# A change to a kernel

A Trainium2 kernel in Tile for eight cores. Each change is traced through the code before it is run; then its result is given, and at the end why.

## The inputs

From the reference program:

~~~python
D_MODEL = 1024
BATCH = 1
SEQ = 512
DEPTH = 1
D_PLE = 256
M_HEADS = 4
M_QK = 128
M_V = 256
M_WIDTH = M_HEADS * M_V
M_CHUNK = 64
CONV_W = 4
A_HEADS = 8
A_DH = 64
A_WIDTH = A_HEADS * A_DH
IDX_HEADS = 8
IDX_DH = 64
TOPK_MAX = 256
Q_BLOCK = 128
REL_BUCKETS = 32
REL_MAX_DIST = 128
D_MIX = M_WIDTH + A_WIDTH
EPS = 1e-6
PROJ_SIZES = [
    M_HEADS * M_QK,
    M_HEADS * M_QK,
    M_WIDTH,
    M_WIDTH,
    M_WIDTH,
    2 * M_HEADS,
    A_WIDTH,
    A_WIDTH,
    A_WIDTH,
    A_WIDTH,
    IDX_HEADS * IDX_DH,
    IDX_DH,
    IDX_HEADS,
]
PROJ_TOTAL = int(sum(PROJ_SIZES))
SPLIT_POINTS = [int(v) for v in np.cumsum(PROJ_SIZES)[:-1]]
kernel_name = "hybrid_mlstm_dsa_parallel_heads"
_drawn_inputs = setup_float32
def setup_float32(seed: int = 0) -> dict:
    key = jax.random.key(0)
    ks = jax.random.split(key, 16)
    f32 = jnp.float32
    x = jax.random.normal(ks[0], (BATCH, SEQ, D_MODEL), f32)
    p = jax.random.normal(ks[1], (DEPTH, BATCH, SEQ, D_PLE), f32)
    w_in = jax.random.normal(ks[2], (DEPTH, D_MODEL, PROJ_TOTAL), f32) * D_MODEL ** -0.5
    i_bias = 0.1 * jax.random.normal(ks[3], (DEPTH, M_HEADS), f32)
    f_bias = jnp.linspace(3.0, 6.0, M_HEADS, dtype=f32)[None] + 0.1 * jax.random.normal(ks[4], (DEPTH, M_HEADS), f32)
    b_gate = jnp.concatenate([i_bias, f_bias], axis=-1)
    conv_w = jax.random.normal(ks[5], (DEPTH, CONV_W, 2 * M_HEADS * M_QK), f32) * CONV_W ** -0.5
    w_out = jax.random.normal(ks[6], (DEPTH, D_MIX, D_MODEL), f32) * D_MIX ** -0.5
    norm_in = 1.0 + 0.1 * jax.random.normal(ks[7], (DEPTH, D_MODEL), f32)
    m_norm = 1.0 + 0.1 * jax.random.normal(ks[8], (DEPTH, M_WIDTH), f32)
    rel_bias = 0.5 * jax.random.normal(ks[9], (REL_BUCKETS, A_HEADS), f32)
    w_ple = jax.random.normal(ks[10], (DEPTH, D_PLE, D_MODEL), f32) * D_PLE ** -0.5
    w_ple_gate = jax.random.normal(ks[11], (DEPTH, D_MODEL, D_MODEL), f32) * D_MODEL ** -0.5
    norm_final = 1.0 + 0.1 * jax.random.normal(ks[12], (D_MODEL,), f32)
    return {"x": x, "p": p, "w_in": w_in, "b_gate": b_gate, "conv_w": conv_w, "w_out": w_out,
            "norm_in": norm_in, "m_norm": m_norm, "rel_bias": rel_bias, "w_ple": w_ple,
            "w_ple_gate": w_ple_gate, "norm_final": norm_final}
def setup_float32(seed=0):
    import zlib
    import numpy as np
    out = dict(_drawn_inputs(seed))
    spreads = {}
    factors = {}
    for name, (base, spread) in spreads.items():
        noise = np.random.default_rng([zlib.crc32(name.encode()), seed]).standard_normal(out[name].shape)
        drawn = base * np.exp(spread * noise) if base else spread * noise
        out[name] = __import__('jax').numpy.asarray(drawn.astype(out[name].dtype))
    for name, factor in factors.items():
        out[name] = (out[name] * factor).astype(out[name].dtype)
    return out
def setup_inputs():
    return {k: jnp.asarray(v).astype(jnp.bfloat16) for k, v in setup_float32(0).items()}
~~~

## The kernel

This version passes the check below.

~~~python
import math
import numpy as np
from concourse import mybir
import concourse.bass as bass
from concourse.libnrt import PhysicalAddress, logical_to_physical_core_id
from concourse.replica_groups import get_cc_xor_peer_info
f32 = mybir.dt.float32
bf = mybir.dt.bfloat16
ALU = mybir.AluOpType
AF = mybir.ActivationFunctionType
AX = mybir.AxisListType
ET = mybir.EngineType
CORES = ("core_a", "core_b", "hbm")
EPS = 1e-6
BIG = 1e30
GRP = [list(range(8))]
def input_shard_spec():
    return {"p": (None, None, CORES, None), "x": (None, CORES, None), "m_norm": (None, CORES)}
def _bf16(a):
    import ml_dtypes
    return np.ascontiguousarray(a.astype(ml_dtypes.bfloat16))
def _constants():
    p = np.arange(128)
    rowsel = np.zeros((12, 4, 128))
    for i in range(4):
        for part in range(3):
            rowsel[part * 4 + i, i, :] = 1.0
    dist = np.maximum(511 - np.arange(1024), 0)
    lg = np.log(np.maximum(dist, 1).astype(np.float32) / np.float32(16))
    large = 16 + (lg / np.float32(math.log(8.0)) * np.float32(16)).astype(np.int32)
    bucket = np.where(dist < 16, dist, np.minimum(large, 31))
    onehot = (np.arange(32)[:, None] == bucket[None, 320:576]).astype(np.float64)
    onehot[31, :] -= 1.0
    half = p // 64
    t = p % 64
    mask = np.zeros((8, 128, 256))
    for c in range(8):
        s = half[:, None] * 256 + np.arange(256)[None, :]
        mask[c] = np.where(s <= (c * 64 + t)[:, None], 0.0, -BIG)
    return _bf16(onehot), _bf16(mask), _bf16(rowsel.reshape(12, 512))
def kernel(tc, ins, outs):
    nc = tc.nc
    V, S, G, T = nc.vector, nc.scalar, nc.gpsimd, nc.tensor
    oh_np, mask_np, rs_np = _constants()
    oh_d = nc.inline_tensor(oh_np, name="k_oh")
    mask_d = nc.inline_tensor(mask_np, name="k_mask")
    rs_d = nc.inline_tensor(rs_np, name="k_rs")
    win = ins["w_in"][0]
    x_d = ins["x"][0]
    with tc.sbuf_pool(name="sb", bufs=1) as sb, \
            tc.sbuf_pool(name="wk", bufs=2) as wk, \
            tc.psum_pool(name="ps", bufs=4) as ps, \
            tc.tile_pool(name="dr", bufs=1, space=bass.MemoryType.DRAM) as drp:
        def mm_tile(shape, dt=f32, name="mm"):
            return ps.tile(shape, dt, name=name, tag="mm", bufs=3)
        def ms_tile(shape, dt=f32, name="ms"):
            return ps.tile(shape, dt, name=name, tag="ms", bufs=1)
        def lg_tile(shape, dt=f32, name="lg"):
            return ps.tile(shape, dt, name=name, tag="lg", bufs=4)
        def st(shape, name, dt=bf):
            return sb.tile(shape, dt, name=name)
        def dma(out, in_):
            return nc.sync.dma_start(out=out, in_=in_)
        def wload(tile_ap, off, n, k0=0, k1=8):
            return dma(tile_ap, win[128 * k0:128 * k1, bass.ds(off, n)].rearrange("(k p) n -> p k n", p=128))
        ikr = st([128, 8, 64], "ikr")
        uT = st([128, 8, 512], "uT")
        uTv = uT[:].rearrange("p k (r t) -> p k r t", r=8)
        qr = st([128, 8, 64], "qr")
        kr = st([128, 9, 512], "kr")
        vr = st([128, 8, 4, 64], "vr")
        azr = st([128, 8, 64], "azr")
        hr = st([128, 8, 2, 64], "hr")
        mxr = st([1, 8, 64], "mxr")
        g8r = st([128, 9, 8], "g8r", f32)
        qkx = st([128, 2, 512], "qkx")
        evs = [st([128, 8, 256], "ev%d" % f) for f in range(2)]
        wrm = st([128, 512], "wrm")
        V.memset(wrm[:], 0.0)
        ones_b = st([128, 128], "ones_b")
        G.memset(ones_b[:], 1.0)
        ident_t = st([128, 128], "ident")
        G.affine_select(out=ident_t[:], in_=ones_b[:], pattern=[[-1, 128]], compare_op=ALU.is_equal, fill=0.0, base=0, channel_multiplier=1)
        ident = ident_t[:]
        def after(inst, dep):
            tc.add_manual_dep(inst.ins, dep.ins.name, mybir.DependencyInfo(mybir.DependencyClass.Sync, mybir.DependencyReason.DATA), reason="queue order")
        with tc.manual_schedule(engines={ET.PE, ET.Activation, ET.DVE, ET.Pool, ET.SP}), \
                tc.collective(replica_groups=GRP, shared_outs=[ikr[:], uT[:], qr[:], kr[:], vr[:], azr[:], hr[:], mxr[:], qkx[:], g8r[:]] + [e[:] for e in evs], sems=13) as cc:
            s_ik, s_u, s_q, s_k, s_v, s_z, s_h, s_m, s_x, s_l, s_g, *s_os = cc.sems
            local = nc.gpsimd.remote_dma_broadcast_local_sem_inc
            def bc(*a, **k):
                return cc.remote_dma_broadcast_einops(*a, local_sem=s_l, **k)
            def token():
                return G.memset(tokt[:], 0.0)
            pair_t = st([128, 2, 64], "pair_b")
            G.affine_select(out=pair_t[:], in_=ones_b[:].rearrange("p (a b) -> p a b", a=2), pattern=[[0, 2], [-1, 64]], compare_op=ALU.is_equal, fill=0.0, base=0, channel_multiplier=1)
            G.affine_select(out=pair_t[:], in_=pair_t[:], pattern=[[0, 2], [-1, 64]], compare_op=ALU.not_equal, fill=1.0, base=-64, channel_multiplier=1)
            pair = st([128, 128], "pair", f32)
            G.tensor_copy(pair[:], pair_t[:].rearrange("p a b -> p (a b)"))
            ceps1 = st([128, 1], "ceps1", f32)
            G.memset(ceps1[:], EPS)
            iqbd = st([128, 4, 2, 64], "iqbd")
            G.memset(iqbd[:], 0.0)
            V.memset(qr[:], 0.0)
            x2 = st([128, 512], "x2")
            dma(x2[:], x_d.rearrange("t (d f) -> d t f", d=2))
            gn8 = st([8, 128], "gn8")
            nc.sync.dma_start(out=gn8[:], in_=ins["norm_in"][0].rearrange("(k p) -> k p", p=128))
            wik = st([128, 8, 72], "wik")
            S.dma_start(out=wik[:], in_=win[:, 6664:6736].rearrange("(k p) n -> p k n", p=128))
            wiq = st([128, 8, 512], "wiq")
            for q in range(4):
                dma(wiq[:, 2 * q:2 * q + 2, :], win[256 * q:256 * q + 256, 6152:6664].rearrange("(k p) n -> p k n", p=128))
            pid = nc.sync.partition_id()
            head = pid // 2
            wif = st([128, 8, 8], "wif")
            dma(wif[:], win[:, 4096:4104].rearrange("(k p) n -> p k n", p=128))
            maskc = st([128, 256], "maskc")
            dma(maskc[:], mask_d[bass.ds(pid, 1), :, :].rearrange("a p f -> (a p) f"))
            oh = st([32, 256], "oh")
            dma(oh[:], oh_d[:, :])
            rb = st([32, 8], "rb")
            dma(rb[:], ins["rel_bias"][:, :])
            bg = st([128, 8], "bg")
            dma(bg[:], ins["b_gate"][0:1, :].to_broadcast([128, 8]))
            w2 = st([128, 8, 128], "w2")
            wload(w2[:, 0:4, 0:64], pid * 64 + 4104, 64, 0, 4)
            wload(w2[:, 0:4, 64:128], pid * 64 + 4616, 64, 0, 4)
            S.preload_act_table_set("natural_log_exp_and_others")
            tokt = st([128, 1], "tokt", f32)
            delta = pair_t[:, 0, :]
            gpid = nc.gpsimd.partition_id()
            ghead = gpid // 2
            Lx = st([128, 129], "Lx", f32)
            G.memset(Lx[:, 0:1], 3e38)
            mrg = st([128, 130], "mrg", f32)
            G.memset(mrg[:, 129:130], -0.1 * BIG)
            def warm(n):
                wp = mm_tile([128, 512], name="wp")
                for _ in range(n):
                    T.matmul(wp[:], lhsT=wrm[:, 0:128], rhs=wrm[:], start=True, stop=True)
            warm(5)
            tp = mm_tile([128, 4, 2, 64], bf, name="tp")
            for c in range(4):
                T.transpose(tp[:, c, :, :].rearrange("p a b -> p (a b)"), x2[:, 128 * c:128 * c + 128], ident)
            ssq = st([128, 1], "ssq", f32)
            sqj = st([128, 512], "sqj")
            S.activation(out=sqj[:], in_=x2[:], func=AF.Square, accum_out=ssq[:])
            gcp = mm_tile([128, 8], bf, name="gcp")
            T.transpose(gcp[:], gn8[:], ident[0:8, 0:8])
            gcol = st([128, 8], "gcol", f32)
            V.tensor_copy(gcol[:], gcp[:])
            xg = st([128, 8, 64], "xg")
            V.tensor_tensor(out=xg[:].rearrange("p (d c) t -> p c d t", d=2), in0=tp[:], in1=gcol[:].rearrange("p (d c) -> p c d", d=2).unsqueeze(3).broadcast_to([128, 4, 2, 64]), op=ALU.mult)
            ssp = ms_tile([128, 64], name="ssp")
            T.matmul(ssp[:], lhsT=ssq[:].broadcast_to([128, 128]), rhs=pair[:, 0:64], start=True, stop=True)
            rstd = st([128, 64], "rstd", f32)
            S.activation(out=rstd[:], in_=ssp[:], func=AF.Ln, scale=1.0 / 1024, bias=ceps1[:])
            S.activation(out=rstd[:], in_=rstd[:], func=AF.Exp, scale=-0.5)
            warm(3)
            uTo = st([128, 8, 64], "uTo")
            for hf in range(2):
                V.tensor_tensor(out=uTo[:, 4 * hf:4 * hf + 4, :], in0=xg[:, 4 * hf:4 * hf + 4, :], in1=rstd[:].unsqueeze(1).broadcast_to([128, 4, 64]), op=ALU.mult)
            ikp = mm_tile([128, 64], name="ikp")
            for k in range(8):
                for d in range(2):
                    T.matmul(ikp[64 * d:64 * d + 64, :], lhsT=wik[:, k, 0:64], rhs=uTo[:, k, :], start=k == 0, stop=k == 7)
            iko = st([128, 64], "iko")
            S.activation(out=iko[:], in_=ikp[:], func=AF.Copy)
            n_ik = bc(ikr[:], iko[:], remote_sem=s_ik, repeat="R p f -> S p R f")
            n_u = bc(uTv, uTo[:], remote_sem=s_u, repeat="R p k f -> S p k R f")
            tok_u = token()
            cc.wait_inc(s_ik, n_ik, acquire=[ikr[:]])
            cc.wait_inc(s_u, n_u, acquire=[uT[:]])
            iwp = ms_tile([128, 4], name="iwp")
            for k in range(8):
                for d in range(2):
                    T.matmul(iwp[64 * d:64 * d + 64, :], lhsT=uTo[:, k, :], rhs=wik[:, k, 64 + d::2], start=k == 0, stop=k == 7)
            iqp = mm_tile([128, 4, 64], name="iqp")
            for k in range(8):
                for j in range(4):
                    T.matmul(iqp[:, j, :], lhsT=wiq[:, k, 128 * j:128 * j + 128], rhs=uTo[:, k, :], start=k == 0 and j == 0, stop=k == 7, skip_group_check=True)
            gp = mm_tile([64, 8], name="gp")
            for k in range(8):
                T.matmul(gp[:], lhsT=uTo[:, k, :], rhs=wif[:, k, :], start=k == 0, stop=k == 7)
            iws = st([128, 4], "iws", f32)
            V.tensor_scalar(out=iws[:], in0=iwp[:], scalar1=float(64 ** -0.5 * 8 ** -0.5), scalar2=None, op0=ALU.mult)
            wsel = st([128, 4, 64], "wsel")
            V.tensor_tensor(out=wsel[:], in0=delta.unsqueeze(1).broadcast_to([128, 4, 64]), in1=iws[:].unsqueeze(2).broadcast_to([128, 4, 64]), op=ALU.mult)
            V.memset(evs[0][:], 0.0)
            S.activation(out=iqbd[0:64, :, 0, :], in_=iqp[0:64], func=AF.Copy)
            S.activation(out=iqbd[64:128, :, 1, :], in_=iqp[64:128], func=AF.Copy)
            g8o = st([64, 8], "g8o", f32)
            S.activation(out=g8o[:], in_=gp[:], func=AF.Copy)
            for arm in tc.SwitchCoreId([ET.Pool], n=128):
                par = arm.logical & 1
                n_g = bc(g8r[64 * par:64 * par + 64, 1 - par:9 - par, :], g8o[:], remote_sem=s_g, repeat="R p f -> S p R f")
            cc.wait_inc(s_g, n_g, acquire=[g8r[:]])
            after(wload(w2[:, 4:8, 0:64], pid * 64 + 4104, 64, 4, 8), tok_u)
            wload(w2[:, 4:8, 64:128], pid * 64 + 4616, 64, 4, 8)
            wv = st([128, 8, 192], "wv")
            for k0 in (0, 4):
                wload(wv[:, k0:k0 + 4, 0:128], pid * 128 + 1024, 128, k0, k0 + 4)
                wload(wv[:, k0:k0 + 4, 128:192], pid * 64 + 5128, 64, k0, k0 + 4)
            po = st([64, 256], "po")
            dma(po[:], ins["p"][0, 0])
            small = st([5, 128], "small")
            dma(small[0:4, :], ins["conv_w"][0][:, bass.ds(head * 128 + (pid % 2) * 512, 128)])
            dma(small[4:5, :], ins["m_norm"][:, :])
            rsl = st([12, 4, 128], "rsl")
            dma(rsl[:].rearrange("p a b -> p (a b)"), rs_d[:, :])
            wz = st([128, 8, 128], "wz")
            wload(wz[:], pid * 128 + 3072, 128)
            wqk = st([128, 8, 128], "wqk")
            wload(wqk[:], head * 128 + (pid % 2) * 512, 128)
            w3 = st([128, 8, 64], "w3")
            wload(w3[:], pid * 64 + 5640, 64)
            wo_ = st([128, 8, 128], "wo_")
            wload(wo_[:], pid * 128 + 2048, 128)
            bdr = drp.tile([8, 256], bf, name="bdr")
            bias = st([128, 4, 640], "bias")
            b0 = bdr[:]
            wple = st([128, 2, 1024], "wple")
            wout = st([128, 12, 1024], "wout")
            wg = st([128, 8, 1024], "wg")
            gfin = st([128, 512], "gfin")
            sel_t = st([128, 2, 2, 64], "sel")
            G.affine_select(out=sel_t[:], in_=ones_b[:].unsqueeze(1).broadcast_to([128, 2, 128]).rearrange("p j (a b) -> p j a b", a=2), pattern=[[-64, 2], [0, 2], [-1, 64]], compare_op=ALU.is_equal, fill=0.0, base=0, channel_multiplier=1)
            sel = sel_t[:].rearrange("p j a b -> p j (a b)")
            ones_f = st([128, 128], "ones_f", f32)
            G.memset(ones_f[:], 1.0)
            tri_t = st([128, 128], "tri", f32)
            G.affine_select(out=tri_t[:], in_=ones_f[:], pattern=[[1, 128]], compare_op=ALU.is_ge, fill=0.0, base=0, channel_multiplier=-1)
            zer = st([128, 512], "zer", f32)
            G.memset(zer[:], 0.0)
            swap_t = st([128, 128], "swap", f32)
            G.affine_select(out=swap_t[:], in_=zer[:, 0:128], pattern=[[-1, 128]], compare_op=ALU.not_equal, fill=1.0, base=64, channel_multiplier=1)
            G.affine_select(out=swap_t[:], in_=swap_t[:], pattern=[[-1, 128]], compare_op=ALU.not_equal, fill=1.0, base=-64, channel_multiplier=1)
            flip_t = st([128, 128], "flip")
            G.affine_select(out=flip_t[:], in_=zer[:, 0:128], pattern=[[1, 128]], compare_op=ALU.not_equal, fill=1.0, base=-63, channel_multiplier=1)
            G.affine_select(out=flip_t[:], in_=flip_t[:], pattern=[[1, 128]], compare_op=ALU.not_equal, fill=1.0, base=-191, channel_multiplier=1)
            flip, tri, swap = flip_t[:], tri_t[:], swap_t[:]
            mhalf = st([128, 1], "mhalf", f32)
            G.memset(mhalf[:], -0.5)
            pad = st([128, 515], "pad")
            G.memset(pad[:, 0:3], 0.0)
            qkscale = st([128, 1], "qkscale", f32)
            G.memset(qkscale[0:64], 0.125)
            G.memset(qkscale[64:128], 1.0)
            c1e18 = st([128, 1], "c1e18", f32)
            G.memset(c1e18[:], 1e-18)
            ceps = st([128, 1], "ceps", f32)
            G.memset(ceps[:], float(math.log(EPS)))
            k256 = st([1, 128], "k256")
            G.memset(k256[:], 256.0)
            G.memset(bias[:], 0.0)
            G.memset(evs[1][:], 0.0)
            rel = st([128, 4, 512], "rel")
            for j in range(4):
                qk = lg_tile([128, 512], name="qk")
                T.matmul(qk[:], lhsT=iqbd[:, j, :, :], rhs=ikr[:], start=True, stop=True)
                if j % 2 == 0:
                    S.activation(out=rel[:, j, :], in_=qk[:], func=AF.Relu)
                else:
                    V.tensor_scalar(out=rel[:, j, :], in0=qk[:], scalar1=0.0, scalar2=None, op0=ALU.max)
            scp = mm_tile([128, 256], name="scp")
            for j in range(4):
                for hf in range(2):
                    T.matmul(scp[64 * hf:64 * hf + 64, :], lhsT=wsel[:, j, :], rhs=rel[:, j, 256 * hf:256 * hf + 256], start=j == 0, stop=j == 3)
            sc0 = st([128, 256], "sc0", f32)
            V.tensor_tensor(out=sc0[:], in0=scp[:], in1=maskc[:], op=ALU.add)
            scw = st([128, 256], "scw", f32)
            marks = []
            def topk(r0, r1):
                for r in range(r0, r1):
                    src = sc0 if r == 0 else scw
                    marks.append(V.max(out=Lx[:, 1 + 8 * r:9 + 8 * r], in_=src[:]))
                    if r < 15:
                        V.match_replace(out=scw[:], in_to_replace=Lx[:, 1 + 8 * r:9 + 8 * r], in_values=src[:], imm_value=-3e38)
            topk(0, 6)
            bsb = st([8, 256], "bsb")
            bp = mm_tile([8, 256], name="bp")
            T.matmul(bp[:], lhsT=rb[:], rhs=oh[:], start=True, stop=True)
            S.activation(out=bsb[:], in_=bp[:], func=AF.Copy)
            def proj(w, name, m=128):
                pt = mm_tile([m, 512], name=name)
                for k in range(8):
                    T.matmul(pt[:], lhsT=w[:, k, :], rhs=uT[:, k, :], start=k == 0, stop=k == 7)
                return pt
            def wpart(t, name, a, b):
                return dma(t[:, a:b, :], ins[name][0][128 * a:128 * b, :].rearrange("(k p) n -> p k n", p=128))
            p2 = proj(w2, "p2")
            qkT = st([128, 512], "qkT")
            gi = st([128, 4, 2], "gi", f32)
            G.tensor_tensor(out=gi[:].unsqueeze(3), in0=g8r[:, 1::2, :].rearrange("p i (a h) -> p i a h", a=2)[:, :, :, bass.ds(ghead, 1)],
                            in1=bg[:].rearrange("p (a h) -> p a h", a=2)[:, :, bass.ds(ghead, 1)].unsqueeze(1).broadcast_to([128, 4, 2, 1]), op=ALU.add)
            fabs = st([128, 4], "fabs", f32)
            S.activation(out=fabs[:], in_=gi[:, :, 1], func=AF.Abs)
            S.activation(out=fabs[:], in_=fabs[:], func=AF.Exp, scale=-1.0)
            lf = st([128, 4], "lf", f32)
            S.activation(out=lf[:], in_=gi[:, :, 1], func=AF.Relu, scale=-1.0)
            S.activation(out=fabs[:], in_=fabs[:], func=AF.Ln, bias=1.0)
            G.tensor_tensor(out=lf[:], in0=lf[:], in1=fabs[:], op=ALU.add)
            pl = st([128, 3], "pl", f32)
            G.tensor_copy(pl[:, 0:1], lf[:, 0:1])
            for q in (1, 2):
                G.tensor_tensor(out=pl[:, q:q + 1], in0=pl[:, q - 1:q], in1=lf[:, q:q + 1], op=ALU.add)
            pvs = [lg_tile([128, 192], name="pv") for _ in range(4)]
            def pvmm(k0, k1):
                for k in range(k0, k1):
                    for i in range(4):
                        T.matmul(pvs[i][:], lhsT=uT[:, k, 128 * i:128 * i + 128], rhs=wv[:, k, :], start=k == 0, stop=k == 7)
            bp_ = ms_tile([128, 4], name="bcum")
            pvmm(0, 1)
            T.matmul(bp_[:], lhsT=tri, rhs=lf[:], start=True, stop=False, skip_group_check=True)
            T.matmul(bp_[:, 1:4], lhsT=ones_f[:], rhs=pl[:], start=False, stop=True, skip_group_check=True)
            ab = st([128, 2, 4], "ab", f32)
            S.activation(out=ab[:, 1, :], in_=bp_[:], func=AF.Copy, scale=-1.0)
            S.activation(out=qkT[:], in_=p2[:], func=AF.Copy, scale=qkscale[:])
            qs = qkT[0:64, :].rearrange("p (s f) -> p s f", s=8)
            G.tensor_tensor(out=ab[:, 0, :], in0=gi[:, :, 0], in1=ab[:, 1, :], op=ALU.subtract)
            abv = ab[:, 0, :]
            parts = st([128, 3, 4], "parts")
            res = st([128, 2, 4], "res", f32)
            G.tensor_copy(parts[:, 0, :], abv)
            G.tensor_tensor(out=res[:, 0, :], in0=abv, in1=parts[:, 0, :], op=ALU.subtract)
            G.tensor_copy(parts[:, 1, :], res[:, 0, :])
            G.tensor_tensor(out=res[:, 1, :], in0=res[:, 0, :], in1=parts[:, 1, :], op=ALU.subtract)
            G.tensor_copy(parts[:, 2, :], res[:, 1, :])
            for arm in tc.SwitchCoreId([ET.Pool], n=128):
                par = arm.logical & 1
                hs = slice(64 * par, 64 * par + 64)
                n_q = bc(qr[hs], qs, remote_sem=s_q, rearrange="R p S f -> S p R f")
                n_k = bc(kr[hs, 1 - par:9 - par, :], qkT[64:128, :], remote_sem=s_k, repeat="R p f -> S p R f")
            cc.wait_inc(s_q, n_q, acquire=[qr[:]])
            cc.wait_inc(s_k, n_k, acquire=[kr[:]])
            lnc = st([128, 4], "lnc", f32)
            G.tensor_scalar(out=lnc[:], in0=ab[:, 0, :], scalar1=float(math.log(128 ** -0.5)), scalar2=None, op0=ALU.add)
            dma(bdr[:], bsb[:])
            pvmm(1, 6)
            trp = ms_tile([12, 128], bf, name="trp")
            T.transpose(trp[:], parts[:].rearrange("p a b -> p (a b)"), ident)
            trs = st([12, 128], "trs")
            S.activation(out=trs[:], in_=trp[:], func=AF.Copy)
            pvmm(6, 8)
            rw = mm_tile([128, 4, 128], name="rw")
            for i in range(4):
                T.matmul(rw[:, i, :], lhsT=rsl[:, i, :], rhs=trs[:], start=True, stop=True)
            vm = st([128, 4, 192], "vm")
            for i in range(4):
                vm_i = S.activation(out=vm[:, i, :], in_=pvs[i][:], func=AF.Copy)
            n_v = bc(vr[:], vm[:, :, 128:192], remote_sem=s_v, repeat="R p a f -> S p R a f")
            cc.wait_inc(s_v, n_v, acquire=[vr[:]])
            colp = ms_tile([128, 16], bf, name="colp")
            T.transpose(colp[:, 0:5], small[:, :], ident[0:5, 0:5])
            cols = st([128, 5], "cols", f32)
            S.activation(out=cols[:], in_=colp[:, 0:5], func=AF.Copy)
            diag = st([128, 4, 128], "diag")
            G.tensor_tensor(out=diag[:], in0=ident.unsqueeze(1).broadcast_to([128, 4, 128]),
                            in1=cols[:, 0:4].unsqueeze(2).broadcast_to([128, 4, 128]), op=ALU.mult)
            mn4 = st([128, 1], "mn4", f32)
            G.tensor_scalar(out=mn4[:], in0=cols[:, 4:5], scalar1=0.5, scalar2=None, op0=ALU.mult)
            M = st([128, 512], "M", f32)
            V.tensor_tensor_scan(out=M[:], data0=rw[:].rearrange("p a b -> p (a b)"), data1=zer[:], initial=0.0, op0=ALU.max, op1=ALU.max)
            mcs = st([128, 4], "mcs", f32)
            for c in range(4):
                dma(mcs[:, c:c + 1], M[0:1, 128 * c:128 * c + 128])
            topk(6, 16)
            for d in range(2):
                i_ = dma(bias[64 * d:64 * d + 64, :, bass.ds(pid * 64, 192)], bass.AP(tensor=b0.tensor, offset=b0.offset + 256 * d, ap=[[1, 64], [512, 4], [1, 192]]))
                if d == 0:
                    after(i_, vm_i)
            wpart(wout, "w_out", 8, 10)
            E = st([128, 4, 512], "E")
            for i in range(4):
                S.activation(out=E[:, i, 128 * i:512], in_=M[:, 128 * i:512], func=AF.Exp, scale=-1.0, bias=lnc[:, i:i + 1])
                dsl = E[:, i, 128 * i:128 * i + 128]
                G.affine_select(out=dsl, in_=dsl, pattern=[[1, 128]], compare_op=ALU.is_ge, fill=0.0, base=0, channel_multiplier=-1)
            nmc = st([128, 4], "nmc", f32)
            G.tensor_tensor(out=nmc[:], in0=mcs[:], in1=ab[:, 1, :], op=ALU.add)
            S.preload_act_table_set("silu_and_others")
            pz = lg_tile([128, 512], name="pz")
            for k in range(8):
                T.matmul(pz[:], lhsT=wz[:, k, :], rhs=uT[:, k, :], start=k == 0, stop=k == 7)
            pT = st([128, 2, 64], "pT")
            ptp = mm_tile([128, 2, 64], bf, name="ptp")
            for k in range(2):
                T.transpose(ptp[:, k, :], po[:, 128 * k:128 * k + 128], ident[0:64, 0:64])
            pq = proj(wqk, "pmq")
            S.activation(out=pad[:, 3:515], in_=pq[:], func=AF.Copy)
            sz = st([128, 512], "sz")
            S.activation(out=sz[:], in_=pz[:], func=AF.Silu)
            S.activation(out=pT[:], in_=ptp[:], func=AF.Copy)
            szm = st([128, 512], "szm")
            G.tensor_scalar(out=szm[:], in0=sz[:], scalar1=mn4[:], scalar2=None, op0=ALU.mult)
            p3 = mm_tile([128, 256], name="p3")
            for k in range(8):
                for d in range(2):
                    T.matmul(p3[64 * d:64 * d + 64, :], lhsT=w3[:, k, :], rhs=uT[:, k, 256 * d:256 * d + 256], start=k == 0, stop=k == 7)
            pc = mm_tile([128, 512], name="pc")
            for j in range(4):
                T.matmul(pc[:], lhsT=diag[:, j, :], rhs=pad[:, j:j + 512], start=j == 0, stop=j == 3)
            azT = st([64, 512], "azT")
            for d in range(2):
                S.activation(out=azT[:, 256 * d:256 * d + 256], in_=p3[64 * d:64 * d + 64, :], func=AF.Copy)
            qko = st([128, 512], "qko")
            qko_i = S.activation(out=qko[:], in_=pc[:], func=AF.Silu)
            azs = azT[:].rearrange("p (s f) -> p s f", s=8)
            for arm in tc.SwitchCoreId([ET.Pool], n=128):
                par = arm.logical & 1
                peer = get_cc_xor_peer_info(arm.logical, 1, node_id_4=arm.node_id_4)
                cc.remote_dma(qkx[:, par, :], qko[:], remote_sem=s_x, pid=peer.peer_pid, routing_id=peer.peer_routing_id, dma_engine_mask=peer.peer_dma_mask, local_sem=s_l)
                n_z = bc(azr[64 * par:64 * par + 64], azs, remote_sem=s_z, rearrange="R p S f -> S p R f")
                G.tensor_copy(qkx[:, par, :], qko[:])
            after(wpart(wout, "w_out", 10, 12), qko_i)
            for a in (0, 2):
                wpart(wout, "w_out", a, a + 2)
            for dh in range(2):
                dma(gfin[64 * dh:64 * dh + 64, :], ins["norm_final"][512 * dh:512 * dh + 512].unsqueeze(0).to_broadcast([64, 512]))
            wpart(wple, "w_ple", 0, 2)
            cc.wait_inc(s_x, 16, acquire=[qkx[:]])
            cc.wait_inc(s_z, n_z, acquire=[azr[:]])
            qm, km = qkx[:, 0, :], qkx[:, 1, :]
            poo = proj(wo_, "poo")
            to = st([128, 512], "to")
            S.activation(out=to[:], in_=poo[:], func=AF.Tanh, scale=0.5)
            azp = st([128, 4, 64], "azp")
            for d in range(2):
                sl = slice(64 * d, 64 * d + 64)
                S.activation(out=azp[sl], in_=azr[sl, d::2, :], func=AF.Tanh, scale=0.5)
            S.preload_act_table_set("natural_log_exp_and_others")
            emc = st([128, 4], "emc", f32)
            S.activation(out=emc[:], in_=nmc[:], func=AF.Exp, scale=-2.0, bias=ceps[:])
            ms = ms_tile([128, 512], name="misc")
            lsw, dcol, rsb = ms[:, 0:129], ms[:, 144:148], ms[:, 160:416].rearrange("p (j t) -> p j t", j=4)
            lgs = []
            def lgmm(j):
                lg = lg_tile([128, 512], name="lg")
                T.matmul(lg[:], lhsT=qr[:, 2 * j:2 * j + 2, :], rhs=kr[:, 2 * j + 1, :], start=True, stop=False, skip_group_check=True)
                T.matmul(lg[:], lhsT=flip, rhs=bias[:, j, 128:640], start=False, stop=False, skip_group_check=True)
                lgs.append(lg)
            def mkmm(j):
                for d in range(2):
                    T.matmul(lgs[j][:, 256 * d:256 * d + 256], lhsT=sel[:, d, :], rhs=msk[:], start=False, stop=True, skip_group_check=True)
            PT = st([128, 4, 512], "PT")
            def stmm(i, dst):
                T.matmul(dst, lhsT=km[:, 128 * i:128 * i + 128], rhs=qm[:, 128 * i:512], start=True, stop=True, skip_group_check=True)
            def ptmul(i, src):
                V.tensor_tensor(out=PT[:, i, 128 * i:512], in0=src, in1=E[:, i, 128 * i:512], op=ALU.mult)
            st0 = mm_tile([128, 512], name="st0")
            lgmm(0)
            stmm(0, st0[:])
            T.matmul(lsw, lhsT=swap, rhs=Lx[:], start=True, stop=True, skip_group_check=True)
            ptmul(0, st0[:])
            thr = st([128, 1], "thr", f32)
            V.tensor_tensor(out=mrg[:, 0:129], in0=lsw[:, 128::-1], in1=Lx[:], op=ALU.min)
            V.reduce_max(out=thr[:], in_=mrg[:], axis=AX.X)
            msk = st([128, 256], "msk")
            V.tensor_scalar(out=msk[:], in0=sc0[:], scalar1=thr[:], scalar2=-BIG, op0=ALU.is_lt, op1=ALU.mult)
            st1 = mm_tile([128, 384], name="st1")
            stmm(1, st1[:])
            ptmul(1, st1[:])
            st2 = mm_tile([128, 384], name="st2")
            stmm(2, st2[:, 0:256])
            stmm(3, st2[:, 256:384])
            ptmul(2, st2[:, 0:256])
            ptmul(3, st2[:, 256:384])
            lgmm(1)
            mkmm(0)
            mkmm(1)
            gt = st([128, 512], "gt")
            for f in range(2):
                fs = slice(256 * f, 256 * f + 256)
                G.tensor_scalar(out=gt[:, fs], in0=to[:, fs], scalar1=1.0, scalar2=None, op0=ALU.add)
                G.tensor_tensor(out=gt[:, fs], in0=gt[:, fs], in1=szm[:, fs], op=ALU.mult)
            feat = st([128, 12, 64], "feat")
            Ps = []
            hold = {}
            sm4 = st([128, 4], "sm4", f32)
            def rmax(j):
                nmx = wk.tile([128, 1], f32, name="nmx", bufs=4)
                V.reduce_max(out=nmx[:], in_=lgs[j][:], axis=AX.X, negate=True)
                P = wk.tile([128, 512], bf, name="P", bufs=4)
                S.activation(out=P[:], in_=lgs[j][:], func=AF.Exp, bias=nmx[:], accum_out=sm4[:, j:j + 1])
                Ps.append(P)
            def transp(j):
                pt_ = mm_tile([128, 4, 128], bf, name="ptp2")
                for c in range(4):
                    T.transpose(pt_[:, c, :], Ps[j][:, 128 * c:128 * c + 128], ident)
                hold[j] = pt_
            def evac(j, eng):
                pts = wk.tile([128, 4, 128], bf, name="pts", bufs=4)
                if eng is S:
                    S.activation(out=pts[:], in_=hold[j][:], func=AF.Copy)
                else:
                    V.tensor_copy(pts[:], hold[j][:])
                hold[j] = pts
            def av(j):
                for d in range(2):
                    h = 2 * j + d
                    for c in range(4):
                        T.matmul(haT[64 * d:64 * d + 64, j, :], lhsT=vr[:, h, c, :], rhs=hold[j][:, c, 64 * d:64 * d + 64], start=c == 0, stop=c == 3)
            hg = st([128, 8, 2, 64], "hg")
            nums = []
            def nummm(f):
                num = mm_tile([128, 256], name="num")
                lo, hi = 256 * f, 256 * f + 256
                for i in range(2 * f + 2):
                    a = max(lo, 128 * i)
                    T.matmul(num[:, a - lo:256], lhsT=vm[:, i, 0:128], rhs=PT[:, i, a:hi], start=i == 0, stop=i == 2 * f + 1, skip_group_check=True)
                nums.append(num)
            def amul(f):
                return V.tensor_tensor(out=hg[:, 4 * f:4 * f + 4, 0, :], in0=nums[f][:].rearrange("p (s f) -> p s f", s=4), in1=gt[:, 256 * f:256 * f + 256].rearrange("p (s f) -> p s f", s=4), op=ALU.mult)
            def nsq(f):
                S.activation(out=hg[:, 4 * f:4 * f + 4, 1, :], in_=nums[f][:].rearrange("p (s f) -> p s f", s=4), func=AF.Square)
            nummm(0)
            lgmm(2)
            nummm(1)
            nsq(0)
            rmax(0)
            for c in range(4):
                for i in range(c + 1):
                    T.matmul(dcol[:, c:c + 1], lhsT=PT[:, i, 128 * c:128 * c + 128], rhs=ones_b[:, 0:1], start=i == 0, stop=i == c, skip_group_check=True)
            nsq(1)
            dnc = st([128, 4], "dnc", f32)
            S.activation(out=dnc[:], in_=dcol, func=AF.Square, scale=float(EPS ** 0.5))
            mkmm(2)
            rmax(1)
            amul(0)
            mxc = st([128, 4], "mxc")
            V.scalar_tensor_tensor(out=mxc[:], in0=emc[:], scalar=float(EPS * math.exp(56.0)), in1=dnc[:], op0=ALU.min, op1=ALU.max)
            mxp = mm_tile([1, 4, 128], bf, name="mxp")
            for c in range(4):
                T.transpose(mxp[:, c, :], mxc[:, c:c + 1], ident)
            amul(1)
            mxs = st([1, 512], "mxs")
            mxs_i = V.tensor_copy(mxs[:], mxp[:].rearrange("p a b -> p (a b)"))
            lgmm(3)
            mkmm(3)
            transp(0)
            evac(0, S)
            rmax(2)
            n_h = bc(hr[:].rearrange("p r a f -> p r (a f)"), hg[:].rearrange("p s a f -> p s (a f)"), remote_sem=s_h, rearrange="R p S f -> S p R f")
            n_m = bc(mxr[:], mxs[:].rearrange("p (s f) -> p s f", s=8), remote_sem=s_m, rearrange="R p S f -> S p R f")
            G.tensor_scalar(out=azp[:], in0=azp[:], scalar1=1.0, scalar2=0.5, op0=ALU.add, op1=ALU.mult)
            for d in range(2):
                sl = slice(64 * d, 64 * d + 64)
                G.tensor_tensor(out=azp[sl], in0=azp[sl], in1=azr[sl, d::2, :], op=ALU.mult)
            after(wpart(wout, "w_out", 4, 6), mxs_i)
            wpart(wout, "w_out", 6, 8)
            for k in (0, 4, 2):
                wpart(wg, "w_ple_gate", k, k + 2)
            for k in (6, 7):
                wpart(wg, "w_ple_gate", k, k + 1)
            cc.wait_inc(s_h, n_h, acquire=[hr[:]])
            cc.wait_inc(s_m, n_m, acquire=[mxr[:]])
            haT = lg_tile([128, 4, 64], name="haT")
            ssm = lg_tile([128, 4, 64], name="ssm")
            rcp = st([128, 4], "rcp", f32)
            def recip(j):
                V.reciprocal(out=rcp[:, j:j + 1], in_=sm4[:, j:j + 1])
            def rsbmm(j):
                for d in range(2):
                    sl = slice(64 * d, 64 * d + 64)
                    T.matmul(rsb[sl, j, :], lhsT=rcp[sl, j:j + 1].broadcast_to([64, 64]), rhs=pair[sl, 0:64], start=True, stop=True, skip_group_check=True)
            recip(0)
            recip(1)
            rmax(3)
            transp(1)
            evac(1, V)
            rsbmm(0)
            rsbmm(1)
            av(0)
            transp(2)
            evac(2, V)
            recip(2)
            rsbmm(2)
            av(1)
            for e in range(2):
                T.matmul(ssm[:], lhsT=ones_b[:], rhs=hr[:, e::2, 1, :], start=e == 0, stop=False, skip_group_check=True)
            T.matmul(ssm[:], lhsT=k256[:], rhs=mxr[0:1, 0::2, :], start=False, stop=True, skip_group_check=True)
            transp(3)
            evac(3, V)
            recip(3)
            rsbmm(3)
            av(2)
            azq = st([128, 4, 64], "azq", f32)
            V.tensor_tensor(out=azq[:], in0=rsb, in1=azp[:], op=ALU.mult)
            av(3)
            rsm = st([128, 4, 64], "rsm", f32)
            S.activation(out=rsm[:], in_=ssm[:], func=AF.Ln, scale=1.0 / 256, bias=c1e18[:])
            S.activation(out=rsm[:], in_=rsm[:], func=AF.Exp, scale=-0.5)
            S.preload_act_table_set("exp_and_others")
            V.tensor_tensor(out=feat[:, 8:12, :], in0=haT[:], in1=azq[:], op=ALU.mult)
            for hh in range(2):
                V.tensor_tensor(out=feat[:, 4 * hh:4 * hh + 4, :].rearrange("p (h e) t -> p h e t", e=2), in0=hr[:, 4 * hh:4 * hh + 4, 0, :].rearrange("p (h e) t -> p h e t", e=2),
                                in1=rsm[:, 2 * hh:2 * hh + 2, :].unsqueeze(2).broadcast_to([128, 2, 2, 64]), op=ALU.mult)
            plp = mm_tile([128, 512], name="plp")
            for k in range(2):
                for dh in range(2):
                    T.matmul(plp[64 * dh:64 * dh + 64, :], lhsT=pT[:, k, :], rhs=wple[:, k, 512 * dh:512 * dh + 512], start=k == 0, stop=k == 1)
            hNs = [lg_tile([128, 256], name="hN") for _ in range(2)]
            def hnmm(f, ks, last=False):
                for k in ks:
                    for dh in range(2):
                        T.matmul(hNs[f][64 * dh:64 * dh + 64, :], lhsT=feat[:, k, :], rhs=wout[:, k, 512 * dh + 256 * f:512 * dh + 256 * f + 256], start=False, stop=last and k == ks[-1], skip_group_check=True)
            for f in range(2):
                T.matmul(hNs[f][:], lhsT=ident, rhs=x2[:, 256 * f:256 * f + 256], start=True, stop=False, skip_group_check=True)
            for f in range(2):
                hnmm(f, (8, 9, 10, 11))
            hnmm(0, tuple(range(8)), True)
            hb = st([128, 512], "hb")
            hTp = mm_tile([128, 4, 2, 64], bf, name="hTp")
            hT = st([128, 8, 64], "hT")
            hTv = hT[:].rearrange("p (d c) t -> p c d t", d=2)
            hnmm(1, tuple(range(5)))
            for f in range(2):
                S.activation(out=hb[:, 256 * f:256 * f + 256], in_=hNs[f][:], func=AF.Copy)
                for c in (2 * f, 2 * f + 1):
                    T.transpose(hTp[:, c, :, :].rearrange("p a b -> p (a b)"), hb[:, 128 * c:128 * c + 128], ident)
                V.tensor_copy(hTv[:, 2 * f:2 * f + 2], hTp[:, 2 * f:2 * f + 2])
                if f == 0:
                    hnmm(1, (5, 6, 7), True)
            pleh = st([128, 512], "pleh")
            S.activation(out=pleh[:], in_=plp[:], func=AF.Copy, scale=0.5)
            xp = st([128, 512], "xp", f32)
            for f in range(2):
                V.tensor_tensor(out=xp[:, 256 * f:256 * f + 256], in0=hNs[f][:], in1=pleh[:, 256 * f:256 * f + 256], op=ALU.add)
            gNs = [mm_tile([128, 256], name="gN") for _ in range(2)]
            for k in (0, 1, 4, 5, 2, 3, 6, 7):
                for f in range(2):
                    for dh in range(2):
                        T.matmul(gNs[f][64 * dh:64 * dh + 64, :], lhsT=hT[:, k, :], rhs=wg[:, k, 512 * dh + 256 * f:512 * dh + 256 * f + 256], start=k == 0, stop=k == 7)
            cc.wait_inc(s_l, 9 * local + 16, acquire_for_writing=[g8o[:], iko[:], uTo[:], qkT[:], vm[:], azT[:], qko[:], hg[:], mxs[:]], block_collective=True)
            hp = st([128, 512], "hp", f32)
            th = st([128, 512], "th")
            s2 = st([128, 2], "s2", f32)
            junk = st([128, 512], "junk")
            for f in range(2):
                fs = slice(256 * f, 256 * f + 256)
                S.activation(out=th[:, fs], in_=gNs[f][:], func=AF.Tanh, scale=0.5)
            for f in range(2):
                fs = slice(256 * f, 256 * f + 256)
                V.tensor_tensor(out=th[:, fs], in0=th[:, fs], in1=pleh[:, fs], op=ALU.mult)
                V.tensor_tensor(out=hp[:, fs], in0=th[:, fs], in1=xp[:, fs], op=ALU.add)
                S.activation(out=junk[:, fs], in_=hp[:, fs], func=AF.Square, scale=1.0 / 32, accum_out=s2[:, f:f + 1])
            s2p = ms_tile([128, 1], name="s2p")
            for f in range(2):
                T.matmul(s2p[:], lhsT=pair[:], rhs=s2[:, f:f + 1], start=f == 0, stop=f == 1)
            r2 = st([128, 1], "r2", f32)
            V.tensor_scalar(out=r2[:], in0=s2p[:], scalar1=EPS, scalar2=None, op0=ALU.add)
            G.tensor_tensor(out=r2[:], in0=r2[:], in1=mhalf[:], op=ALU.pow)
            on = st([128, 512], "on")
            for f in range(2):
                fs = slice(256 * f, 256 * f + 256)
                V.scalar_tensor_tensor(out=on[:, fs], in0=hp[:, fs], scalar=r2[:], in1=gfin[:, fs], op0=ALU.mult, op1=ALU.mult)
            for arm in tc.SwitchCoreId([ET.Pool]):
                rank = arm.logical % 8
                if rank == 0:
                    for f in range(2):
                        cc.wait_inc(s_os[f], 80, acquire=[evs[f][:]])
                else:
                    peer = get_cc_xor_peer_info(arm.logical, rank, node_id_4=arm.node_id_4)
                    for f in range(2):
                        cc.remote_dma(evs[f][:, rank, :], on[:, 256 * f:256 * f + 256], remote_sem=s_os[f], pid=peer.peer_pid, routing_id=peer.peer_routing_id, dma_engine_mask=peer.peer_dma_mask)
            ov = outs[0][0].rearrange("(r t) d -> t r d", t=64)
            S.dma_start(out=outs[0][0][0:64, :].rearrange("t (d f) -> d t f", d=2), in_=on[:])
            for f in range(2):
                for dh in range(2):
                    (nc.sync, S)[dh].dma_start(out=ov[:, 1:8, 512 * dh + 256 * f:512 * dh + 256 * f + 256], in_=evs[f][64 * dh:64 * dh + 64, 1:8, :])
~~~

## The check

Each version is built for the chip and then run in the instruction-level simulator with its race detector on. The run must end, and the outputs must be finite and agree with the reference within bounds. A version can fail by a data race, a semaphore race, a deadlock, NaN or inf, wrong values, a read of memory that it has not written, or a refusal by the build. The simulator fills memory that was never written with NaN and refuses most reads of bytes that still belong to an earlier tile. Tile gives a tile its slot at its first write; tiles of one tag take their slots in the order in which the code first writes them, while other ready work may be reordered; a deadlock over slots is found when the kernel is built.

## Change 1, to the kernel above

~~~diff
--- before.py
+++ after.py
@@ -102,6 +102,7 @@
             iqbd = st([128, 4, 2, 64], "iqbd")
             G.memset(iqbd[:], 0.0)
             V.memset(qr[:], 0.0)
+            V.memset(evs[1][:], 0.0)
             x2 = st([128, 512], "x2")
             dma(x2[:], x_d.rearrange("t (d f) -> d t f", d=2))
             gn8 = st([8, 128], "gn8")
@@ -135,6 +136,8 @@
             G.memset(Lx[:, 0:1], 3e38)
             mrg = st([128, 130], "mrg", f32)
             G.memset(mrg[:, 129:130], -0.1 * BIG)
+            bias = st([128, 4, 640], "bias")
+            G.memset(bias[:], 0.0)
             def warm(n):
                 wp = mm_tile([128, 512], name="wp")
                 for _ in range(n):
@@ -218,7 +221,6 @@
             wo_ = st([128, 8, 128], "wo_")
             wload(wo_[:], pid * 128 + 2048, 128)
             bdr = drp.tile([8, 256], bf, name="bdr")
-            bias = st([128, 4, 640], "bias")
             b0 = bdr[:]
             wple = st([128, 2, 1024], "wple")
             wout = st([128, 12, 1024], "wout")
@@ -253,8 +255,6 @@
             G.memset(ceps[:], float(math.log(EPS)))
             k256 = st([1, 128], "k256")
             G.memset(k256[:], 256.0)
-            G.memset(bias[:], 0.0)
-            G.memset(evs[1][:], 0.0)
             rel = st([128, 4, 512], "rel")
             for j in range(4):
                 qk = lg_tile([128, 512], name="qk")
@@ -277,7 +277,7 @@
                     marks.append(V.max(out=Lx[:, 1 + 8 * r:9 + 8 * r], in_=src[:]))
                     if r < 15:
                         V.match_replace(out=scw[:], in_to_replace=Lx[:, 1 + 8 * r:9 + 8 * r], in_values=src[:], imm_value=-3e38)
-            topk(0, 6)
+            topk(0, 7)
             bsb = st([8, 256], "bsb")
             bp = mm_tile([8, 256], name="bp")
             T.matmul(bp[:], lhsT=rb[:], rhs=oh[:], start=True, stop=True)
@@ -289,6 +289,7 @@
                 return pt
             def wpart(t, name, a, b):
                 return dma(t[:, a:b, :], ins[name][0][128 * a:128 * b, :].rearrange("(k p) n -> p k n", p=128))
+            warm(4)
             p2 = proj(w2, "p2")
             qkT = st([128, 512], "qkT")
             gi = st([128, 4, 2], "gi", f32)
@@ -363,9 +364,8 @@
             M = st([128, 512], "M", f32)
             V.tensor_tensor_scan(out=M[:], data0=rw[:].rearrange("p a b -> p (a b)"), data1=zer[:], initial=0.0, op0=ALU.max, op1=ALU.max)
             mcs = st([128, 4], "mcs", f32)
-            for c in range(4):
-                dma(mcs[:, c:c + 1], M[0:1, 128 * c:128 * c + 128])
-            topk(6, 16)
+            mcp = ms_tile([128, 4], name="mcp")
+            topk(7, 16)
             for d in range(2):
                 i_ = dma(bias[64 * d:64 * d + 64, :, bass.ds(pid * 64, 192)], bass.AP(tensor=b0.tensor, offset=b0.offset + 256 * d, ap=[[1, 64], [512, 4], [1, 192]]))
                 if d == 0:
@@ -376,9 +376,10 @@
                 S.activation(out=E[:, i, 128 * i:512], in_=M[:, 128 * i:512], func=AF.Exp, scale=-1.0, bias=lnc[:, i:i + 1])
                 dsl = E[:, i, 128 * i:128 * i + 128]
                 G.affine_select(out=dsl, in_=dsl, pattern=[[1, 128]], compare_op=ALU.is_ge, fill=0.0, base=0, channel_multiplier=-1)
+            S.preload_act_table_set("silu_and_others")
+            S.activation(out=mcs[:], in_=mcp[:], func=AF.Copy)
             nmc = st([128, 4], "nmc", f32)
             G.tensor_tensor(out=nmc[:], in0=mcs[:], in1=ab[:, 1, :], op=ALU.add)
-            S.preload_act_table_set("silu_and_others")
             pz = lg_tile([128, 512], name="pz")
             for k in range(8):
                 T.matmul(pz[:], lhsT=wz[:, k, :], rhs=uT[:, k, :], start=k == 0, stop=k == 7)
@@ -386,6 +387,8 @@
             ptp = mm_tile([128, 2, 64], bf, name="ptp")
             for k in range(2):
                 T.transpose(ptp[:, k, :], po[:, 128 * k:128 * k + 128], ident[0:64, 0:64])
+            for c in range(4):
+                T.matmul(mcp[:, c:c + 1], lhsT=M[0:1, 128 * c:128 * c + 128], rhs=ones_f[0:1, 0:1], start=True, stop=True, skip_group_check=True)
             pq = proj(wqk, "pmq")
             S.activation(out=pad[:, 3:515], in_=pq[:], func=AF.Copy)
             sz = st([128, 512], "sz")
~~~

### Trace

1. Hunks in order.
   - `V.memset(evs[1][:], 0.0)` moves from Pool to DVE, early.
   - `bias` and its Pool memset move up, beside `mrg`.
   - The old `bias` declaration goes.
   - The two old Pool memsets go.
   - `topk(0, 6)` becomes `topk(0, 7)`.
   - `warm(4)` is added before `p2`, with one more tile of tag "mm" (3 slots).
   - The four DMAs into `mcs` go; `mcp`, [128, 4] f32, tag "ms" (1 slot), is created; `topk(6, 16)` becomes `topk(7, 16)`.
   - The silu preload moves up, and `S.activation(out=mcs[:], in_=mcp[:], func=AF.Copy)` is added before `nmc`.
   - Four matmuls into `mcp` are added after the `ptp` transposes.

2. `evs[1]`: does the clear still precede every remote write? Remote writes into it come only from the last `SwitchCoreId`, `cc.remote_dma(evs[f][:, rank, :], ...)`. A sender needs `on`, which depends on `hr` and thus on data that every core broadcasts much later. The DVE memset now sits before even the first DVE copy, `gcol`, and DVE is a strict FIFO, so this core's `uTo`, and with it its `hg`, comes behind it. The move makes the clear earlier, not later.

3. `bias`: the Pool memset writes [128, 4, 640]; then `dma(bias[64 * d:64 * d + 64, :, bass.ds(pid * 64, 192)], ...)` overwrites columns pid*64 to pid*64+191, at most 639 for pid 7. `lgmm` reads 128:640. The tile is declared before its memset and all later uses keep the name. In bounds, and the write order is tracked on the tile.

4. `topk`: first call r = 0..6, columns 1..56 of `Lx`; second r = 7..15, columns 57..128. r = 0 reads `sc0`, r = 7 reads `scw` as left by r = 6, and r = 15 skips `match_replace`. The same 16 rounds in the same order; `marks` is only appended to.

5. `warm(4)`: could the extra "mm" tile block? Its predecessors are `scp` (read by `sc0`) and `bp` (read by `bsb`); both readers are written earlier in the code and do not need `wp`. `wp` has no reader, so it frees after its fourth matmul, and `p2` follows. `wrm` was cleared at the start. No cycle.

6. The "ms" slot: in code order the tag goes ssp, iwp, bcum, trp, colp, `mcp`, misc, s2p. `colp` is last read by the `cols` copy, which precedes `mcp` on ACT. So the bank is free for `mcp` once `cols` is done.

7. New matmul operands: `M[0:1, 128 * c:128 * c + 128]` is f32, K = 1, M = 128; `ones_f[0:1, 0:1]` is f32 with N = 1. The product is M[0, 128c + p] in column c, row p, the value that the removed DMAs moved. `start=True` on each column clears the bank's bits, not its data, and nothing accumulates, so four columns in one bank are sound. `ones_f` is set far earlier.

8. Who writes `mcp` before its first read? In code order: `mcp = ms_tile([128, 4], name="mcp")` writes nothing. Then come the E loop, the preload, `S.activation(out=mcs[:], in_=mcp[:], func=AF.Copy)`, `nmc`, eight `pz` matmuls, two `ptp` transposes, and only then the loop `T.matmul(mcp[:, c:c + 1], ...)`. No line between creation and the copy touches `mcp`.

9. Could the tracker make the copy wait for the matmuls? Dependencies come from the access history as instructions are traced. When the copy is traced, the history of `mcp` is empty, so it has no producer to wait on. The matmuls, traced later, are writers after a reader and must wait for the copy. The block is under `manual_schedule` for PE and ACT, so no reordering of these queues in the code's favour is printed. The order is read first, write second, on every trip c = 0..3.

10. What does the copy read? A tile gets its slot at its first write, and that write is the matmul at c = 0, after the copy. So the read meets a tile with no written bytes: either bytes last belonging to earlier tiles of this slot, `colp` among them, or NaN fill. Both are refused as reads of unwritten or foreign data. If the slot were demanded at the read, reader and writer could instead wait on each other at build; the printed lines do not show that handling. Downstream, `mcs` feeds `nmc`, `emc` and `mxc`, so even an accepted read gives a wrong floor.

11. Silu preload before Copy: Copy is among the cheap functions that the Trainium skill's ScalarE page says every set carries, so the table move is harmless.

12. Weighing: the moved memsets, `topk` split, `warm(4)` and matmul operands hold. The copy of `mcp` placed ahead of its only writers fails on every schedule. The expected first failure is a read of memory not yet written; a build-time deadlock or refusal over the unslotted tile is the lesser alternative.

Verdict before the run: it reads memory that it has not written, or goes out of bounds (chance of passing: 3 in 100).

### Result

The version read memory that it had not written, or went out of bounds.

~~~text
concourse.bass_interp.WorkerFailure: Worker process crashed during simulation: 1 (exit code 1), 2 (exit code 1), 3 (exit code 1), 4 (exit code 1), 5 (exit code 1), 6 (exit code 1), 7 (exit code 1), 8 (exit code 1)
Worker 1 raised RuntimeError: Attempt to read data for psum tensor mcp_903 (id: 26) accessed memory that's potentially conflicting with
- bcum_568 (line 57, id: 22)
- trp_868 (line 57, id: 23)
- colp_892 (line 57, 
~~~

## Trying a fix

Steps 8 to 10 found this fault. The refused read is of `mcp_903` (id: 26), by the ACT copy; the listed tiles, `bcum_568`, `trp_868` and `colp_892`, held the "ms" bank before. The list is cut after `colp_892`. The copy and its reader `nmc` must follow the four matmuls.

~~~diff
--- before.py
+++ after.py
@@ -378,7 +378,4 @@
                 G.affine_select(out=dsl, in_=dsl, pattern=[[1, 128]], compare_op=ALU.is_ge, fill=0.0, base=0, channel_multiplier=-1)
             S.preload_act_table_set("silu_and_others")
-            S.activation(out=mcs[:], in_=mcp[:], func=AF.Copy)
-            nmc = st([128, 4], "nmc", f32)
-            G.tensor_tensor(out=nmc[:], in0=mcs[:], in1=ab[:, 1, :], op=ALU.add)
             pz = lg_tile([128, 512], name="pz")
             for k in range(8):
@@ -390,4 +387,7 @@
             for c in range(4):
                 T.matmul(mcp[:, c:c + 1], lhsT=M[0:1, 128 * c:128 * c + 128], rhs=ones_f[0:1, 0:1], start=True, stop=True, skip_group_check=True)
+            S.activation(out=mcs[:], in_=mcp[:], func=AF.Copy)
+            nmc = st([128, 4], "nmc", f32)
+            G.tensor_tensor(out=nmc[:], in0=mcs[:], in1=ab[:, 1, :], op=ALU.add)
             pq = proj(wqk, "pmq")
             S.activation(out=pad[:, 3:515], in_=pq[:], func=AF.Copy)
~~~

The first matmul now gives `mcp` its slot after `cols` has read `colp`; all four columns are written before the copy, and `misc` waits for that copy. The ACT queue gains a wait on PE, but the matmuls need only `M`, `ones_f` and the free bank, none of them behind the copy. No tile is added. The remaining risk is a fault the crash hid, in the early `evs[1]` clear or `warm(4)`; both trace clean. Chance of passing: 90 in 100.

The patched version passed the check.

The pass confirms that the copy and `nmc` belong after the four matmuls, and that the rest of change 1, with the early `evs[1]` clear and `warm(4)`, passes in this combination; neither was tested alone, and the patched version was not run on a chip. The patch cures the fault and keeps the whole change. It gives up only an earlier place for the copy and `nmc`. Moving the matmul loop above the copy would be another place to mend.

## Why change 1 failed

The deciding rule is the check's: most reads of bytes that still belong to an earlier tile are refused, and the ACT copy's read of `mcp` is one of them. The order of lines comes from the code. Before the change, four DMAs filled `mcs` straight from `M`, ahead of `nmc` and with no PSUM tile between.

A chip would be harmed too (not run): `mcs` would take leftover bank contents instead of M's row, and through `nmc` and `emc` could spoil `mxc`.

The trace in hindsight. Steps 8 and 9 decided it, and both hold.

The message shows step 10's first case, which closes its doubt between earlier tiles' bytes and NaN fill. It also closes the doubt about a build deadlock, since simulation began.

Step 5, "Its predecessors are `scp` ... and `bp`", omits `gp`. The tag has three slots, so `gp`, read by the `g8o` copy, is the third tile that must be weighed. The conclusion stands, since that reader is also earlier, and the patched version passed with `warm(4)` in place.

To carry over. When a DMA is replaced by a PSUM tile filled by matmuls and copied out, check that the copy stands after those matmuls in the code, since Tile orders a read only behind writers already traced. In PSUM, a later tile of a one-slot tag lies on the bytes that earlier tiles of the tag have written.
